# A change to a kernel

A Trainium2 kernel in raw Bass. Each change is traced through the code before it is run; then its result is given, and at the end why.

## The inputs

From the reference program:

~~~python
D_MODEL = 1024
BATCH = 1
SEQ = 512
DEPTH = 1
MIX_WIDTH = D_MODEL
HEAD_DIM = 64
N_HEADS = (MIX_WIDTH // 2) // HEAD_DIM
N_KV_HEADS = 2
ATTN_WIDTH = N_HEADS * HEAD_DIM
KV_WIDTH = N_KV_HEADS * HEAD_DIM
CONV_CH = MIX_WIDTH - ATTN_WIDTH
CONV_GROUPS = CONV_CH // HEAD_DIM
CONV_W = 31
IN_WIDTH = ATTN_WIDTH + 2 * KV_WIDTH + 2 * CONV_CH
Q_BLOCK = 128
GRID_W = 64
ROPE_THETA = 10000.0
ROPE_AXIS_DIM = HEAD_DIM // 2
N_KEYS = 128
N_EXPERTS = N_KEYS * N_KEYS
PEER_HEADS = 8
PEER_DQ = 256
PEER_TOPK = 16
TOKEN_CHUNK = 128
EPS = 1e-6
NORM_EPS = 1e-6
RWKV_HEAD = 64
RWKV_HEADS = D_MODEL // RWKV_HEAD
RWKV_DIM = RWKV_HEADS * RWKV_HEAD
DECAY_LORA = 64
ICLR_LORA = 64
GATE_LORA = 160
GN_EPS = 64e-5
RWKV_SPLIT = (RWKV_DIM, RWKV_DIM, RWKV_DIM, DECAY_LORA, ICLR_LORA, GATE_LORA)
RWKV_COLS = sum(RWKV_SPLIT)
NSA_HEAD = 64
NSA_HEADS = D_MODEL // NSA_HEAD
NSA_GROUPS = 4
NSA_HPG = NSA_HEADS // NSA_GROUPS
NSA_KV = NSA_GROUPS * NSA_HEAD
CMP_BLOCK = 32
SLC_BLOCK = 64
def setup_inputs(seed=0):
    out = dict(first_inputs(seed))
    for name, value in second_inputs(seed + 1).items():
        if name != "x":
            out[name + "_2"] = value
    return out
def setup_inputs(seed=0):
    import zlib
    import numpy as np
    out = dict(_drawn_inputs(seed))
    spreads = {}
    factors = {'q_norm_g': 7.224,
     'k_norm_g': 7.859,
     'conv_ln_b': 3.293,
     'rwkv_ln_b_2': 3.805,
     'cmp_pos_k_2': 8.0,
     'ffn_conv_b_2': 3.555}
    for name, (base, spread) in spreads.items():
        noise = np.random.default_rng([zlib.crc32(name.encode()), seed]).standard_normal(out[name].shape)
        drawn = base * np.exp(spread * noise) if base else spread * noise
        out[name] = __import__('jax').numpy.asarray(drawn.astype(out[name].dtype))
    for name, factor in factors.items():
        out[name] = (out[name] * factor).astype(out[name].dtype)
    return out
~~~

## The kernel

This version passes the check below. Parts that the changes do not touch are left out, as marked.

~~~python
import math
from contextlib import ExitStack
import numpy as np
import concourse.bass as bass
from concourse import mybir
F32 = mybir.dt.float32
BF16 = mybir.dt.bfloat16
U32 = mybir.dt.uint32
ALU = mybir.AluOpType
ACT = mybir.ActivationFunctionType
AX = mybir.AxisListType.X
P = 128
D = 1024
S = 512
NT = S // P
KD = D // P
# ... lines 17 to 27 left out
PH, TOPK, NKEYS = 8, 16, 128
# ... lines 29 to 68 left out
class Core:
    def __init__(self, nc, dram, ctx):
        self.nc, self.dram, self.ctx = nc, dram, ctx
        self.ps = ctx.enter_context(nc.psum_tensor("banks", [P, 8, 512], F32))
        self.sems = []
        self.kept_sems = []
    def sb(self, name, shape, dt=F32):
        return self.ctx.enter_context(self.nc.sbuf_tensor(name, shape, dt))
    def sem(self, name):
        self.sems.append(self.nc.alloc_semaphore(name))
        return self.sems[-1]
# ... lines 80 to 89 left out
def load_constants(k):
# ... lines 91 to 94 left out
    k.xl = k.sb("act_lo", [P, KD, S], BF16)
    k.room = k.sb("shared_room", [P, KD, S])
# ... lines 97 to 102 stand in the diff
        self.raw, self.hi, self.lo = raw, hi, lo
def new_slot(k, ctx, name):
# ... lines 105 to 107 left out
class First:
    def __init__(self, k, name, run, slot, sem=None):
        sem = sem or k.sem
        self.run, self.slot = run, slot
# ... lines 112 to 116 left out
        self.low_done = sem(f"{name}_first_lo_done")
    def load_quarter(self, sp, q):
        rows = self.quarters[q]
        for a, src in self.run.source(0):
            sp.dma_start(self.slot.raw[:, rows, a:a + src.shape[-1]], src[:, rows]).then_inc(self.landed[q], 16)
    def load(self, sp):
        for q in range(QS):
            self.load_quarter(sp, q)
    def high(self, act, q):
        rows, cols = self.quarters[q], slice(0, self.run.width)
        act.wait_ge(self.landed[q], 16 * len(self.run.source(0)))
        act.copy(self.slot.hi[:, rows, cols], self.slot.raw[:, rows, cols]).then_inc(self.high_done, 1)
# ... lines 129 to 133 left out
class TileNorm:
    def __init__(self, k, ctx, name, gain, banks, xn, first=None):
        def sb(part, shape):
            return ctx.enter_context(k.nc.sbuf_tensor(f"{name}_{part}", shape, F32))
        self.k, self.gain, self.banks, self.xn = k, gain, banks, xn
        self.first = first
        self.row = sb("gain_row", [P, D])
        self.st = sb("stats", [P, 4, NT])
        self.row_landed, self.squares, self.means, self.roots, self.inverted, self.scaled, self.turned, self.high_done, \
            self.low_done = [k.sem(f"{name}_{s}") for s in ("row_landed", "squares", "means", "roots", "inverted", "scaled",
                                                            "turned", "high_done", "low_done")]
    def tile(self, t):
# ... lines 146 to 151 stand in the diff
    def mean(self, dve, t):
        dve.wait_ge(self.squares, t + 1)
        dve.tensor_scalar(self.st[:, 1, t:t + 1], self.st[:, 0, t:t + 1], 1.0 / D, EPS, ALU.mult, ALU.add).then_inc(self.means, 1)
    def root(self, act, t):
        act.wait_ge(self.means, t + 1)
        act.activation(self.st[:, 2, t:t + 1], self.st[:, 1, t:t + 1], ACT.Sqrt).then_inc(self.roots, 1)
    def scale(self, dve, t):
# ... lines 159 to 163 left out
        for h in range(2):
            half = slice(h * 512, (h + 1) * 512)
# ... lines 166 to 177 left out
        bank = self.k.ps[:, self.banks(t, h), :].rearrange("p (c t) -> p c t", t=P)
        return self.k.xh[:, 4 * h:4 * h + 4, toks], self.k.xl[:, 4 * h:4 * h + 4, toks], bank
    def high(self, act, t):
        for h in range(2):
            hi, lo, bank = self.columns(t, h)
            act.wait_ge(self.turned, 2 * t + h + 1)
            act.copy(hi, bank).then_inc(self.high_done, 1)
# ... lines 185 to 189 left out
    def columns_ready(self, pe, d):
        pe.wait_ge(self.low_done, 2 * NT - 1 if d < 4 else 2 * NT)
class BankNorm:
    def __init__(self, k, ctx, name, gain, bank, tmp, junk):
        def sb(part, shape):
            return ctx.enter_context(k.nc.sbuf_tensor(f"{name}_{part}", shape, F32))
        self.k, self.gain, self.bank, self.tmp, self.junk = k, gain, bank, tmp, junk
        self.row = sb("gain_row", [P, D])
        self.st = sb("stats", [P, 6, NT])
        self.row_landed, self.squares, self.summed, self.means, self.roots, self.inverted, self.scaled, self.added = [
# ... lines 200 to 205 stand in the diff
    def mean(self, dve, t):
        st = self.st
# ... lines 208 to 211 left out
    def root(self, act, t):
        act.wait_ge(self.means, t + 1)
        act.activation(self.st[:, 4, t:t + 1], self.st[:, 3, t:t + 1], ACT.Sqrt).then_inc(self.roots, 1)
    def scale_and_add(self, dve, t):
# ... lines 216 to 220 left out
        halves = [slice(h * 512, (h + 1) * 512) for h in range(2)]
        for h, half in enumerate(halves):
# ... lines 223 to 226 left out
        for h, half in enumerate(halves):
            dve.wait_ge(self.scaled, 2 * t + h + 1)
            dve.tensor_tensor(self.k.x[:, t, half], self.tmp[:, t % 2, half], self.k.x[:, t, half], ALU.add
                              ).then_inc(self.added, 1)
class Chunks:
    def __init__(self, count, width, weights_stationary, source, take=None, acts=None, helper=None, helper_waits=None,
                 helper_frees=False, before=None, enter=None, rows=None, sums=None):
        self.count, self.width, self.stationary = count, width, weights_stationary
        self.source, self.take, self.acts = source, take, acts
        self.helper, self.helper_waits, self.helper_frees = helper, helper_waits, helper_frees
        self.before, self.enter = before, enter
# ... lines 238 to 244 stand in the diff
        first = First(k, name, runs[0], slots[0])
    plan = [(r, local) for r in runs for local in range(r.count)]
    total = len(plan)
    taken_by, helped_by = [0], [0]
    for r, _ in plan:
        taken_by.append(taken_by[-1] + (4 if r.take else 0))
        helped_by.append(helped_by[-1] + (4 if r.helper else 0))
    landed = [k.sem(f"{name}_landed{s}") for s in range(2)]
    hi_done, lo_done, ready, helped, taken = [k.sem(f"{name}_{s}") for s in ("hi_done", "lo_done", "bank_ready", "bank_helped",
                                                                             "bank_taken")]
    def weights(c):
        r, local = plan[c]
        slot = slots[c % 2]
        return [part[:, 0:r.rows(local), 0:r.width] for part in (slot.raw, slot.hi, slot.lo)]
    def bank(c, j):
        return ps[:, 4 * (c % 2) + j, :]
# ... lines 261 to 273 left out
    progress = Progress()
    progress.ready, progress.taken, progress.taken_by, progress.total = ready, taken, taken_by, total
    with nc.Block() as block:
# ... lines 277 to 286 left out
        def _(sp):
            def load(c):
                if c >= 2:
                    wait_low(sp, c - 2)
                raw, _, _ = weights(c)
                for a, src in plan[c][0].source(plan[c][1]):
# ... lines 293 to 295 left out
            if own:
                first.load(sp)
            if total > 1:
# ... lines 299 to 316 stand in the diff
        @block.scalar
        def _(act):
            def high(c):
                r, local = plan[c]
                raw, hi, _ = weights(c)
                pieces = len(r.source(local))
                act.wait_ge(landed[c % 2], 16 * pieces_before(c) + 16 * pieces)
# ... lines 324 to 331 stand in the diff
            def help_chunk(c):
                r, local = plan[c]
                if r.helper is None:
                    return
                for j in range(4):
                    act.wait_ge(ready, 4 * c + (j + 1))
                    if r.helper_waits is not None:
                        r.helper_waits(act, progress, c, local, j)
# ... lines 340 to 355 left out
            def low(c):
                raw, hi, lo = weights(c)
                dve.wait_ge(hi_done, c)
                dve.tensor_tensor(lo, raw, hi, ALU.subtract).then_inc(lo_done, 1)
# ... lines 360 to 386 left out
        def _(pe):
# ... lines 388 to 416 left out
            elif own:
                for q, rows in enumerate(first.quarters):
                    pe.wait_ge(first.low_done, q + 1)
                    for j in range(4):
                        m = rows_of_bank(0, j, rows)
                        if q == QS - 1:
                            m.then_inc(ready, 1)
            for c in range(1 if lead is not None or own else 0, total):
# ... lines 425 to 429 left out
class NormBetween:
    def __init__(self, norm):
# ... lines 432 to 437 stand in the diff
            norm.root(act, t)
            norm.high(act, t)
    def vector(self, dve, progress, take):
        norm = self.norm
        for t in range(NT):
            take(t)
# ... lines 444 to 454 left out
class PostBetween:
    def __init__(self, post, norm):
# ... lines 457 to 462 stand in the diff
        for t in range(NT):
# ... lines 464 to 497 stand in the diff
            sp.dma_start(self.k.dram["out"][t * P:(t + 1) * P, :], self.k.x[:, t, :]).then_inc(self.stored, 16)
        sp.wait_ge(self.stored, 16 * NT)
class FirstNorm:
    def __init__(self, k, norm, first):
        self.k, self.norm, self.first = k, norm, first
# ... lines 503 to 508 stand in the diff
            sp.dma_start(k.x[:, t, :], k.dram["x"][t * P:(t + 1) * P, :]).then_inc(self.x_landed[t], 16)
# ... lines 510 to 566 stand in the diff
    def source(local):
        return [(0, view[:, :, bass.ds(local * width + first, width)])]
    return source
NQK = NH + NKV
class MixIn:
    def __init__(self, k, ctx, qkv, ag):
        def sb(name, shape):
            return ctx.enter_context(k.nc.sbuf_tensor(name, shape, F32))
# ... lines 575 to 578 left out
        self.st = sb("qk_stats", [P, 4, NT, NQK])
# ... lines 580 to 587 left out
        self.count = 0
    def load(self, sp):
        sp.dma_start(self.rope[:], self.k.dram["rope"].rearrange("(t p) c -> p t c", p=P)).then_inc(self.loaded, 16)
        sp.dma_start(self.gains[:], self.k.dram["qk_gains"]).then_inc(self.loaded, 16)
    def link(self, dve, ins):
        self.count += 1
        ins.then_inc(self.steps, 1)
        dve.wait_ge(self.steps, self.count)
# ... lines 596 to 607 left out
        qk, st = self.qkv[:, :, 0:NQK * HD], self.st
# ... lines 609 to 616 left out
        t, qkv, st, sq, rope, rot = j, self.qkv, self.st, self.sq, self.rope, self.rot
# ... lines 618 to 625 left out
        for half in range(2):
# ... lines 627 to 642 left out
        def sb(name, shape, dt=F32):
            return stage.enter_context(nc.sbuf_tensor(name, shape, dt))
# ... lines 645 to 710 left out
                def link(ins):
                    mix.link(dve, ins)
# ... lines 713 to 867 left out
class EarlyColumns:
    def __init__(self, k, ctx, rows):
        def sb(name, shape, dt=F32):
            return ctx.enter_context(k.nc.sbuf_tensor(name, shape, dt))
        self.k = k
        self.keys = sb("keys", [P, 2, NKEYS])
        self.iota16 = sb("iota16", [P, TOPK])
# ... lines 875 to 894 left out
    def store(self, sp, i):
        sp.wait_ge(self.ge_done, i + 1)
        sp.dma_start(self.k.dram["early_gelu"][:, i, :], self.ge[:, i % 4, :]).then_inc(self.ge_stored[i % 4], 16)
# ... lines 898 to 903 left out
    def bank(self, i):
        return 4 + i % 4 if i < EARLY_PICKING else 6 + i % 2
# ... lines 906 to 928 left out
    def gelu(self, act, i):
        act.wait_ge(self.h_ready, i + 1)
# ... lines 931 to 936 stand in the diff
    with ExitStack() as stage:
        def sb(name, shape, dt=F32):
            return stage.enter_context(nc.sbuf_tensor(name, shape, dt))
        keys, iota16 = early.keys, early.iota16
        sc = sb("key_scores", [P, 2, NHH, NKEYS])
# ... lines 942 to 954 stand in the diff
        out = sb("picked", [P, 2, 3, PH * TOPK])
        flatf = sb("picked_rows_f", [P, 2, PH * TOPK])
# ... lines 957 to 959 left out
        sc_read = k.sem("keys_read")
# ... lines 961 to 966 left out
        with nc.Block() as block:
# ... lines 968 to 1031 left out
            def _(dve):
# ... lines 1033 to 1043 left out
                count = [0]
                def link(ins):
                    count[0] += 1
                    ins.then_inc(steps, 1)
                    dve.wait_ge(steps, count[0])
# ... lines 1049 to 1079 stand in the diff
                    gate = rows.gates[:] if t == 0 else out[:, slot, 2, :]
                    ins = dve.tensor_tensor(gate.rearrange("p (h k) -> p h k", k=TOPK), ex[:, slot],
                                            tot[:, 1, :].unsqueeze(2).to_broadcast([P, PH, TOPK]), ALU.mult)
                    if t == 0:
                        link(ins)
                        for f in range(2):
                            link(dve.scalar_tensor_tensor(flatf[:, f, :], out[:, slot, f, :], float(NKEYS), out[:, slot, 1 - f, :],
# ... lines 1087 to 1092 stand in the diff
    def __init__(self, k, ctx):
        def sb(name, shape, dt=F32):
            return ctx.enter_context(k.nc.sbuf_tensor(name, shape, dt))
# ... lines 1096 to 1100 left out
        self.first = sb("first_tile_normed", [P, D])
# ... lines 1102 to 1131 left out
        first = stage.enter_context(nc.sbuf_tensor("one_hot_first", [P, 2, NB // TI, NKEYS, TI], BF16))
# ... lines 1133 to 1137 left out
        halves = k.sem("picked_as_16")
# ... lines 1139 to 1145 left out
        stored = [k.sem(f"piece_stored{s}") for s in range(2)]
# ... lines 1147 to 1153 left out
                def store(c):
                    sp.wait_ge(kept, QUADS * c + QUADS)
                    sp.dma_start(k.dram["gates"][c], tab[:, c % 2]).then_inc(stored[c % 2], 16)
# ... lines 1157 to 1232 left out
    at0, end, out = d * DT, (d + 1) * DT, []
# ... lines 1234 to 1236 left out
        at0 = stop
# ... lines 1238 to 1243 left out
        def sb(name, shape, dt=F32):
            return stage.enter_context(nc.sbuf_tensor(name, shape, dt))
# ... lines 1246 to 1278 left out
        added = k.sem("gathered_row_added")
# ... lines 1280 to 1452 left out
class AfterExperts:
    def __init__(self, k, ctx, norm, first, xn):
        def sb(name, shape):
            return ctx.enter_context(k.nc.sbuf_tensor(name, shape, F32))
        self.k, self.norm, self.first, self.junk = k, norm, first, xn
        self.acc = sb("expert_sums", [P, KD, DT])
        self.row = sb("final_gain_row", [P, D])
        self.st = sb("final_stats", [P, 4, NT])
        self.row_landed, self.by_act, self.by_dve, self.turned, self.added, self.squares, self.means, self.roots, \
            self.inverted, self.scaled = [k.sem(f"final_{s}") for s in (
# ... lines 1463 to 1476 stand in the diff
            half = slice(h * 512, (h + 1) * 512)
            dve.wait_ge(self.turned, n + 1)
            dve.tensor_tensor(self.k.x[:, t, half], self.k.ps[:, SUM_BANKS[n], :], self.k.x[:, t, half], ALU.add
                              ).then_inc(self.added, 1)
    def square(self, act, t):
        if t >= 1:
            act.wait_ge(self.added, 2 * t)
        act.activation(self.junk[:, t, :], self.k.x[:, t, :], ACT.Square, accum_out=self.st[:, 0, t:t + 1]
                       ).then_inc(self.squares, 1)
    def mean(self, dve, t):
        dve.wait_ge(self.squares, t + 1)
        dve.tensor_scalar(self.st[:, 1, t:t + 1], self.st[:, 0, t:t + 1], 1.0 / D, EPS, ALU.mult, ALU.add).then_inc(self.means, 1)
    def root(self, act, t):
        act.wait_ge(self.means, t + 1)
        act.activation(self.st[:, 2, t:t + 1], self.st[:, 1, t:t + 1], ACT.Sqrt).then_inc(self.roots, 1)
    def scale(self, dve, t):
# ... lines 1493 to 1498 left out
    def square_scaled(self, act, t):
        act.wait_ge(self.scaled, t + 1)
# ... lines 1501 to 1506 stand in the diff
        self.root(act, 0)
# ... lines 1508 to 1557 stand in the diff
        norm = self.norm
        for n in range(2 * (NT - 1)):
# ... lines 1560 to 1562 left out
            for c in range(4):
                last = pe.transpose(self.k.ps[:, SUM_BANKS[n], c * P:(c + 1) * P],
# ... lines 1565 to 1576 stand in the diff
    return 4 + 2 * (t % 2) + h
def tail_banks(t, h):
    return 2 * t + h
class GateParts:
    RAW = 3
    def __init__(self, k, ctx, count):
        def sb(name, shape, dt=F32):
            return ctx.enter_context(k.nc.sbuf_tensor(name, shape, dt))
        self.k, self.count = k, count
        self.raw = sb("gate_parts_raw", [P, self.RAW, KD, P])
        self.parts = sb("gate_parts", [P, 2, 2, KD, P], BF16)
        self.landed = [k.sem(f"gate_parts_landed{n}") for n in range(self.RAW)]
        self.stored = [k.sem(f"gate_parts_stored{n}") for n in range(2)]
# ... lines 1590 to 1596 stand in the diff
        c, half = divmod(p, 2)
        first = RW_COLS + NSA_COLS + half * D + c * P
        sp.dma_start(self.raw[:, p % self.RAW], self.w_in[:, :, first:first + P]).then_inc(self.landed[p % self.RAW], 16)
    def high(self, act, p):
        act.wait_ge(self.landed[p % self.RAW], 16 * (p // self.RAW + 1))
        if p >= 2:
            act.wait_ge(self.stored[p % 2], 16 * (p // 2))
        act.copy(self.parts[:, p % 2, 0], self.raw[:, p % self.RAW]).then_inc(self.w_high, 1)
    def low(self, pool, p):
        pool.wait_ge(self.w_high, p + 1)
        pool.tensor_tensor(self.parts[:, p % 2, 1], self.raw[:, p % self.RAW], self.parts[:, p % 2, 0],
                           ALU.subtract).then_inc(self.w_low, 1)
# ... lines 1609 to 1614 stand in the diff
def block_one(k):
    nc = k.nc
    with ExitStack() as stage:
        qkv = stage.enter_context(nc.sbuf_tensor("qkv_tokens", [P, NT, QKV], F32))
        ag = stage.enter_context(nc.sbuf_tensor("glu_columns", [P, 2 * KC, S], F32))
        w = k.dram["w_in"]
        mix = MixIn(k, stage, qkv, ag)
        runs = [Chunks(2, QKV // 2, False, weight_columns(w, 0, QKV // 2), mix.squares, helper=mix.keep_qkv, helper_frees=True),
# ... lines 1623 to 1627 left out
        with ExitStack() as inner:
            xn = inner.enter_context(nc.sbuf_tensor("norm1_scaled", [P, NT, D], F32))
# ... lines 1630 to 1632 left out
            stream_product(k, "w_in", runs, [k.slot0, new_slot(k, inner, "w_in")], first=first, lead=lead, beside=mix.load,
                           along=lead.cols_in, zeroed=pads)
# ... lines 1635 to 1643 left out
    with ExitStack() as stage:
        sel = stage.enter_context(nc.sbuf_tensor("picked_columns", [P, 3, DT], F32))
        early = EarlyColumns(k, stage, rows)
        def along(sp, progress, lo_done):
# ... lines 1648 to 1651 left out
        with ExitStack() as inner:
            pq = inner.enter_context(nc.sbuf_tensor("peer_queries", [P, 2 * PH, S], F32))
            with ExitStack() as weights:
                xn = pq[:, 0:2 * NT, :].rearrange("p (t h) s -> p t (h s)", h=2)
                norm = TileNorm(k, weights, "norm2", "norm2_g", tail_banks, xn, first=rows.first[:])
                def columns_ready(pe, progress, local, j, d):
                    if local == 0 and j == 0 and d in (0, 4):
                        norm.columns_ready(pe, d)
                query_run = Chunks(4, 512, True, weight_columns(k.dram["peer_wq"], 0, 512),
# ... lines 1661 to 1667 stand in the diff
        run_experts(k, rows)
# ... lines 1669 to 1723 left out
    def __init__(self, eng, engine, sems):
        self.eng, self.engine, self.sems = eng, engine, sems
        self.tile, self.n = {}, {}
    def begin(self, part, j):
        self.tile[part], self.n[part] = j, 0
    def done(self, part, ins, name="-", hold=False):
# ... lines 1730 to 1735 left out
    def wait(self, part, engine, j, name, before=0):
# ... lines 1737 to 1740 left out
    turn(0, 0, invert=True, chained=False, prepare=True)
# ... lines 1742 to 1747 left out
        def sb(name, shape, dt=F32):
            return ctx.enter_context(k.nc.sbuf_tensor(name, shape, dt))
# ... lines 1750 to 1764 left out
        def sb(name, shape, dt=F32):
            return stage.enter_context(nc.sbuf_tensor(name, shape, dt))
# ... lines 1767 to 1783 left out
        L = sb("low", [P, 2, 2, NCH, P], BF16)
# ... lines 1785 to 1787 left out
        added = sb("added", [P, 2, 2, 2, NCH * HALF], BF16)
# ... lines 1789 to 1791 left out
        st = sb("state", [P, 2, P])
# ... lines 1793 to 1815 left out
        stored = [k.sem(f"rw_gates_stored{n}") for n in range(2)]
# ... lines 1817 to 2143 left out
                def root(j):
                    steps.wait("prepare", "tensor", j, "norm")
                    done(act.activation(nrm[:], ps[:, 0, :], ACT.Sqrt), "root")
# ... lines 2147 to 2473 left out
        self.stored = [k.sem(f"z_stored{n}") for n in range(3)]
# ... lines 2475 to 2479 left out
        def sb(name, shape):
            return ctx.enter_context(self.k.nc.sbuf_tensor(name, shape, F32))
# ... lines 2482 to 2486 left out
    def bank(self, p):
        return (2 if p < CAUSAL_FIRST else 6) + p % 2
# ... lines 2489 to 2493 left out
    def store(self, sp, p):
        sp.wait_ge(self.mixed, p + 1)
        rows = slice(0, self.width(p))
        sp.dma_start(self.k.dram["z"][p, rows], self.zout[rows, p % 3, :]).then_inc(self.stored[p % 3], 16)
# ... lines 2498 to 2554 left out
def nsa_projection(k, ctx, q, ckv, ks, kw, v, gl, cw, ri, ob):
    split = k.sem("nsa_in_split")
# ... lines 2557 to 2561 left out
    KC0, KS0, VS0, KW0, VW0, GL0 = (base + n for n in (1024, 1536, 1792, 2048, 2304, 2560))
    def halves(first, second, width):
        return lambda local: [(0, w[:, :, bass.ds(first(local), width)]), (width, w[:, :, bass.ds(second(local), width)])]
# ... lines 2565 to 2569 left out
    def take_compressed(dve, c, j, bank):
# ... lines 2571 to 2575 left out
    def take_keys(dve, c, j, bank):
# ... lines 2577 to 2585 left out
        for g in range(2):
            own = slice(g * HD, (g + 1) * HD)
# ... lines 2588 to 2591 left out
    def take_values(dve, c, j, bank):
        splits[0] += 1
        dve.tensor_copy(v[0][:, j, :], bank).then_inc(split, 1)
        dve.wait_ge(split, splits[0])
        return dve.tensor_tensor(v[1][:, j, :], bank, v[0][:, j, :], ALU.subtract)
    runs = [
# ... lines 2598 to 2606 stand in the diff
    lead = AfterExperts(k, ctx, norm, first, ob)
    def along(sp, progress, lo_done):
        sp.wait_ge(norm.turned, 2 * NT)
        cw.load(k, sp)
        sp.wait_ge(progress.ready, 4 * 5)
        for p in range(2):
            ri.load(sp, p)
# ... lines 2614 to 2619 left out
class CompressedTables:
    def __init__(self, k, ctx):
        self.tabs = ctx.enter_context(k.nc.sbuf_tensor("cmp_tables", [P, NT, 2, S], F32))
        self.landed = k.sem("cmp_tables_landed")
class Alibi:
    def __init__(self, k, ctx):
# ... lines 2626 to 2639 left out
        def sb(name, shape):
            return stage.enter_context(nc.sbuf_tensor(name, shape, F32))
# ... lines 2642 to 2743 left out
        def sb(name, shape):
            return stage.enter_context(nc.sbuf_tensor(name, shape, F32))
# ... lines 2746 to 2748 left out
        st = sb("cmp_stats", [P, 4, H])
# ... lines 2750 to 2802 left out
                def link(ins):
                    count[0] += 1
                    ins.then_inc(steps, 1)
                    dve.wait_ge(steps, count[0])
# ... lines 2807 to 2860 left out
        def sb(name, shape, dt=F32):
            return stage.enter_context(nc.sbuf_tensor(name, shape, dt))
# ... lines 2863 to 2871 left out
        both = sb("nsa_both", [P, NT, HD])
# ... lines 2873 to 2973 left out
                def link(ins):
                    count[0] += 1
                    ins.then_inc(steps, 1)
                    dve.wait_ge(steps, count[0])
# ... lines 2978 to 3024 left out
    turned, high, low, stored = [k.sem(f"nsa_out_{s}") for s in ("turned", "high", "low", "stored")]
# ... lines 3026 to 3053 left out
        self.count = 0
# ... lines 3055 to 3067 left out
        def link(ins):
            self.count += 1
            ins.then_inc(self.steps, 1)
            dve.wait_ge(self.steps, self.count)
        n = 4 * local + j
        own, theirs = self.sig[:, n, 0, :], self.other[:, n, :]
# ... lines 3074 to 3100 left out
        def link(ins):
            n[0] += 1
            ins.then_inc(self.steps, 1)
            dve.wait_ge(self.steps, self.NSTEP * c + n[0])
# ... lines 3105 to 3112 left out
        ins = dve.scalar_tensor_tensor(acc[:, j, :], zin[:, j, 0:S], vec(FCONV_AT, 3), acc[:, j, :], ALU.mult, ALU.add)
# ... lines 3114 to 3123 left out
        def sb(name, shape, dt=F32):
            return stage.enter_context(k.nc.sbuf_tensor(name, shape, dt))
# ... lines 3126 to 3139 left out
        post = BankNorm(k, stage, "mix_post", "norm_mix_post_2", lambda t, h: 4 * h + t, tmp, xn)
        norm = TileNorm(k, stage, "ffn_pre", "norm_ffn_pre_2", lambda t, h: 4 * h + t, xn)
# ... lines 3142 to 3176 left out
        def sb(name, shape, dt=F32, stage=mixing):
            return stage.enter_context(k.nc.sbuf_tensor(name, shape, dt))
# ... lines 3179 to 3314 left out
~~~

## The check

Each version is built for the chip and then run in the instruction-level simulator with its race detector on. The run must end, and the outputs must be finite and agree with the reference within bounds. A version can fail by a data race, a semaphore race, a deadlock, NaN or inf, wrong values, a read of memory that it has not written, or a refusal by the build. The simulator fills memory that was never written with NaN and refuses most reads of bytes that still belong to an earlier tile.

## Change 1, to the kernel above

~~~diff
--- before.py
+++ after.py
@@ -97,6 +97,7 @@
     k.oah = k.sb("shared_hi", [P, KD, S], BF16)
     k.oal = k.sb("shared_lo", [P, KD, S], BF16)
     k.slot0 = Slot(k.room[:], k.oah[:], k.oal[:])
+    k.ones1 = k.sb("one_a_row", [P, 1])
 QS = 4
 class Slot:
     def __init__(self, raw, hi, lo):
@@ -146,6 +147,8 @@
         return self.first if t == 0 and self.first is not None else self.xn[:, t, :]
     def load(self, sp):
         sp.dma_start(self.row[:], self.k.dram[self.gain].unsqueeze(0).to_broadcast([P, D])).then_inc(self.row_landed, 16)
+    def table(self, act):
+        act.activation(self.st[:, 2, 0:1], self.k.ones1[:], ACT.Sqrt)
     def square(self, act, t):
         act.activation(self.xn[:, t, :], self.k.x[:, t, :], ACT.Square,
                        accum_out=self.st[:, 0, t:t + 1]).then_inc(self.squares, 1)
@@ -200,6 +203,8 @@
             k.sem(f"{name}_{s}") for s in ("row_landed", "squares", "summed", "means", "roots", "inverted", "scaled", "added")]
     def load(self, sp):
         sp.dma_start(self.row[:], self.k.dram[self.gain].unsqueeze(0).to_broadcast([P, D])).then_inc(self.row_landed, 16)
+    def table(self, act):
+        act.activation(self.st[:, 4, 0:1], self.k.ones1[:], ACT.Sqrt)
     def square(self, act, t, h):
         act.activation(self.junk[:, t, h * 512:(h + 1) * 512], self.k.ps[:, self.bank(t, h), :], ACT.Square,
                        accum_out=self.st[:, h, t:t + 1]).then_inc(self.squares, 1)
@@ -238,7 +243,7 @@
         self.rows = rows or (lambda local: KD)
         self.sums = sums or (lambda local: (0, True, True))
 def stream_product(k, name, runs, slots, first=None, lead=None, tail=None, along=None, beside=None, zeroed=None,
-                   split=None, split_run=None):
+                   split=None):
     nc, ps = k.nc, k.ps
     own = first is None
     if own:
@@ -299,18 +304,20 @@
                 load(1)
             if beside is not None:
                 beside(sp)
+            if split is not None:
+                for p in range(split.RAW):
+                    split.load(sp, p)
             for c in range(2, total):
                 load(c)
-                if split is not None and plan[c] == (split_run, 1):
-                    for p in range(split.RAW):
-                        split.load(sp, p)
+                if split is not None:
+                    for p in split.beside_chunk(c - 2):
+                        split.pass_on(sp, p)
             if along is not None:
                 along(sp, progress, lo_done)
             if split is not None:
-                for p in range(split.count):
-                    split.store(sp, p)
-                    if p + split.RAW < split.count:
-                        split.load(sp, p + split.RAW)
+                for c in (total - 2, total - 1):
+                    for p in split.beside_chunk(c):
+                        split.pass_on(sp, p)
                 split.finish(sp)
             if tail is not None:
                 tail.sync(sp)
@@ -324,8 +331,8 @@
                 if c >= 2:
                     act.wait_ge(ready, 4 * (c - 1))
                 act.copy(hi, raw).then_inc(hi_done, 1)
-                if split is not None and r is split_run:
-                    for p in split.beside_chunk(local):
+                if split is not None:
+                    for p in split.beside_chunk(c):
                         split.high(act, p)
             def pieces_before(c):
                 return sum(len(plan[n][0].source(plan[n][1])) for n in range(1, c) if n % 2 == c % 2)
@@ -432,6 +439,7 @@
         self.norm = norm
     def scalar(self, act, progress, c):
         norm = self.norm
+        norm.table(act)
         for t in range(NT):
             act.wait_ge(progress.taken, progress.taken_by[c] + t + 1)
             norm.square(act, t)
@@ -457,6 +465,66 @@
         self.post, self.norm = post, norm
     def scalar(self, act, progress, c):
         post, norm = self.post, self.norm
+        def second_half(t):
+            act.wait_ge(progress.ready, 4 * c + t + 1)
+            post.square(act, t, 1)
+            post.root(act, t)
+        def again(t):
+            act.wait_ge(post.added, 2 * t + 2)
+            norm.square(act, t)
+            norm.root(act, t)
+        post.table(act)
+        for t in range(NT):
+            act.wait_ge(progress.ready, 4 * (c - 1) + t + 1)
+            post.square(act, t, 0)
+        second_half(0)
+        second_half(1)
+        again(0)
+        second_half(2)
+        again(1)
+        norm.high(act, 0)
+        second_half(3)
+        again(2)
+        norm.high(act, 1)
+        again(3)
+        norm.high(act, 2)
+        norm.high(act, 3)
+    def vector(self, dve, progress, take):
+        post, norm = self.post, self.norm
+        def own(t):
+            post.mean(dve, t)
+            post.scale_and_add(dve, t)
+        def again(t):
+            norm.mean(dve, t)
+            norm.scale(dve, t)
+        own(0)
+        own(1)
+        again(0)
+        own(2)
+        again(1)
+        norm.low(dve, 0)
+        own(3)
+        again(2)
+        norm.low(dve, 1)
+        again(3)
+        norm.low(dve, 2)
+        norm.low(dve, 3)
+    def tensor(self, pe, bank):
+        norm = self.norm
+        bank(0)
+        bank(1)
+        bank(2)
+        norm.turn(pe, 0)
+        bank(3)
+        for t in range(1, NT):
+            norm.turn(pe, t)
+class StoreTail:
+    def __init__(self, k, post):
+        self.k, self.post = k, post
+        self.stored = k.sem("result_stored")
+    def scalar(self, act, progress, c):
+        post = self.post
+        post.table(act)
         for t in range(NT):
             act.wait_ge(progress.ready, 4 * (c - 1) + t + 1)
             post.square(act, t, 0)
@@ -464,34 +532,13 @@
             act.wait_ge(progress.ready, 4 * c + t + 1)
             post.square(act, t, 1)
             post.root(act, t)
-            if norm is not None:
-                act.wait_ge(post.added, 2 * t + 2)
-                norm.square(act, t)
-                norm.root(act, t)
-                norm.high(act, t)
     def vector(self, dve, progress, take):
-        post, norm = self.post, self.norm
         for t in range(NT):
-            post.mean(dve, t)
-            if norm is not None and t >= 1:
-                norm.low(dve, t - 1)
-            post.scale_and_add(dve, t)
-            if norm is not None:
-                norm.mean(dve, t)
-                norm.scale(dve, t)
-        if norm is not None:
-            norm.low(dve, NT - 1)
+            self.post.mean(dve, t)
+            self.post.scale_and_add(dve, t)
     def tensor(self, pe, bank):
         for t in range(NT):
             bank(t)
-        if self.norm is not None:
-            for t in range(NT):
-                self.norm.turn(pe, t)
-class StoreTail(PostBetween):
-    def __init__(self, k, post):
-        super().__init__(post, None)
-        self.k = k
-        self.stored = k.sem("result_stored")
     def sync(self, sp):
         for t in range(NT):
             sp.wait_ge(self.post.added, 2 * t + 2)
@@ -503,6 +550,7 @@
         self.x_landed = [k.sem(f"x_landed{t}") for t in range(NT)]
         self.ident_landed = k.sem("ident_landed")
         self.cols_landed = k.sem("cols_landed")
+        self.one_set = k.sem("one_set")
     def sync(self, sp):
         k = self.k
         def tile(t):
@@ -510,57 +558,66 @@
         tile(0)
         self.norm.load(sp)
         sp.dma_start(k.ident[:], k.dram["ident"]).then_inc(self.ident_landed, 16)
-        tile(1)
         self.first.load_quarter(sp, 0)
         self.first.load_quarter(sp, 1)
-        tile(2)
+        tile(1)
         self.first.load_quarter(sp, 2)
         self.first.load_quarter(sp, 3)
+        tile(2)
         tile(3)
         sp.dma_start(k.cols[:], k.dram["cols"]).then_inc(self.cols_landed, 16)
     def cols_in(self, sp, progress, lo_done):
         sp.wait_ge(self.cols_landed, 16)
     def pool(self, pool):
-        for q in range(QS):
-            self.first.low(pool, q)
+        pool.memset(self.k.ones1[:], 1.0).then_inc(self.one_set, 1)
     def scalar(self, act, first):
         norm = self.norm
         def square(t):
             act.wait_ge(self.x_landed[t], 16)
             norm.square(act, t)
             norm.root(act, t)
+        act.wait_ge(self.one_set, 1)
+        norm.table(act)
         square(0)
-        square(1)
-        norm.high(act, 0)
         first.high(act, 0)
         first.high(act, 1)
-        square(2)
-        norm.high(act, 1)
+        norm.high(act, 0)
+        square(1)
         first.high(act, 2)
         first.high(act, 3)
+        norm.high(act, 1)
+        square(2)
+        norm.high(act, 2)
         square(3)
-        norm.high(act, 2)
         norm.high(act, 3)
     def vector(self, dve):
-        norm = self.norm
-        for t in range(NT):
+        norm, first = self.norm, self.first
+        norm.mean(dve, 0)
+        norm.scale(dve, 0)
+        first.low(dve, 0)
+        first.low(dve, 1)
+        norm.low(dve, 0)
+        norm.mean(dve, 1)
+        norm.scale(dve, 1)
+        first.low(dve, 2)
+        first.low(dve, 3)
+        norm.low(dve, 1)
+        for t in (2, 3):
             norm.mean(dve, t)
-            if t >= 2:
-                norm.low(dve, t - 2)
             norm.scale(dve, t)
-        norm.low(dve, NT - 2)
-        norm.low(dve, NT - 1)
+            norm.low(dve, t)
     def tensor(self, pe, weights_split, bank, ready):
         norm = self.norm
         pe.wait_ge(self.ident_landed, 16)
         norm.turn(pe, 0)
-        norm.turn(pe, 1)
-        weights_split()
+        pe.wait_ge(self.first.low_done, QS // 2)
         for t in range(NT):
             pe.wait_ge(norm.low_done, 2 * t + 2)
             bank(t, slice(0, KD // 2))
-            if t + 2 < NT:
-                norm.turn(pe, t + 2)
+            if t + 1 < NT:
+                norm.turn(pe, t + 1)
+            if t == 0:
+                weights_split()
             bank(t, slice(KD // 2, KD)).then_inc(ready, 1)
 def weight_columns(w, first, width):
     view = w.rearrange("(k p) n -> p k n", p=P)
@@ -931,6 +988,8 @@
         if i >= 4:
             act.wait_ge(self.ge_stored[i % 4], 16 * (i // 4))
         act.activation(self.ge[:, i % 4, :], self.k.ps[:, self.bank(i), 0:DT], ACT.Gelu_apprx_tanh).then_inc(self.ge_done, 1)
+PIECES = ((0, 0, 1, 16), (16, 1, 3, 8), (32, 3, 8, 4), (52, 8, 16, 1))
+CANDIDATES = 60
 def pick_experts(k, pq, sel, rows, early):
     nc, ps = k.nc, k.ps
     NHH = 2 * PH
@@ -942,13 +1001,18 @@
         sc2 = sb("key_scores_rest", [P, NHH, NKEYS])
         val = sb("key_best", [P, NHH, TOPK])
         idx = sb("key_best_at", [P, NHH, TOPK], U32)
-        idxf = sb("key_best_at_f", [P, NHH, TOPK])
-        cand = sb("pair_scores", [P, PH, TOPK * TOPK])
-        cand2 = sb("pair_scores_rest", [P, PH, TOPK * TOPK])
+        idx16 = sb("key_best_at_16", [P, 2, PH * TOPK, 2], BF16)
+        cand = sb("pair_scores", [P, PH, CANDIDATES])
+        cand2 = sb("pair_scores_rest", [P, PH, CANDIDATES])
         best = sb("pair_best", [P, PH, TOPK])
         pos = sb("pair_best_at", [P, PH, TOPK], U32)
-        half = sb("pair_halves", [P, 2, PH * TOPK], U32)
-        halff = sb("pair_halves_f", [P, 2, PH * TOPK])
+        posf = sb("pair_best_at_f", [P, PH * TOPK])
+        past = sb("pair_pieces_past", [P, 5, PH * TOPK])
+        shift = sb("pair_shifts", [P, 4, PH * TOPK], U32)
+        line = sb("pair_lines", [P, PH * TOPK])
+        half16 = sb("pair_halves_16", [P, 2, PH * TOPK], BF16)
+        iota256 = sb("iota_16_by_16", [P, TOPK, TOPK], BF16)
+        hits = sb("pair_hits", [P, 2, PH, TOPK, TOPK], BF16)
         top = sb("pair_shifted", [P, PH, TOPK])
         ex = sb("pair_exp", [P, 2, PH, TOPK])
         tot = sb("pair_sum", [P, 2, PH])
@@ -1049,31 +1113,62 @@
                 def tile(t, slot):
                     dve.wait_ge(kept, t + 1)
                     best_of(NHH, lambda m: sc[:, slot, m, :], sc2, val, idx, link)
-                    dve.tensor_copy(idxf[:], idx[:]).then_inc(sc_read, 1)
+                    at4 = idx[:].rearrange("p (h f) j -> p h f j", f=2)
+                    for f in range(2):
+                        ins = dve.tensor_copy(idx16[:, f].rearrange("p (h j) two -> p h j two", j=TOPK),
+                                              at4[:, :, f, :].unsqueeze(3).to_broadcast([P, PH, TOPK, 2]))
+                    ins.then_inc(sc_read, 1)
                     v4 = val[:].rearrange("p (h f) j -> p h f j", f=2)
-                    link(dve.tensor_tensor(cand[:].rearrange("p h (a b) -> p h a b", b=TOPK),
-                                           v4[:, :, 0, :].unsqueeze(3).to_broadcast([P, PH, TOPK, TOPK]),
-                                           v4[:, :, 1, :].unsqueeze(2).to_broadcast([P, PH, TOPK, TOPK]), ALU.add))
+                    for at0, a0, a1, width in PIECES:
+                        n = a1 - a0
+                        ins = dve.tensor_tensor(cand[:, :, at0:at0 + n * width].rearrange("p h (a b) -> p h a b", b=width),
+                                                v4[:, :, 0, a0:a1].unsqueeze(3).to_broadcast([P, PH, n, width]),
+                                                v4[:, :, 1, 0:width].unsqueeze(2).to_broadcast([P, PH, n, width]), ALU.add)
+                    link(ins)
                     best_of(PH, lambda m: cand[:, m, :], cand2, best, pos, link)
                     if t >= 1:
                         dve.wait_ge(expd, t)
                     dve.tensor_tensor(top[:], best[:], best[:, :, 0:1].to_broadcast([P, PH, TOPK]),
                                       ALU.subtract).then_inc(shifted, 1)
                     flat = pos[:].rearrange("p h k -> p (h k)")
-                    dve.tensor_scalar(half[:, 0, :], flat, 4, None, ALU.logical_shift_right)
-                    link(dve.tensor_scalar(half[:, 1, :], flat, 15, None, ALU.bitwise_and))
-                    link(dve.tensor_copy(halff[:], half[:]))
+                    link(dve.tensor_copy(posf[:], flat))
+                    dve.tensor_scalar(past[:, 0, :], posf[:], float(PIECES[1][0]), None, ALU.is_ge)
+                    dve.tensor_scalar(past[:, 1, :], posf[:], float(PIECES[2][0]), None, ALU.is_ge)
+                    link(dve.tensor_scalar(past[:, 2, :], posf[:], float(PIECES[3][0]), 2.0, ALU.is_ge, ALU.mult))
+                    dve.tensor_tensor(past[:, 3, :], past[:, 0, :], past[:, 1, :], ALU.add)
+                    link(dve.scalar_tensor_tensor(past[:, 4, :], past[:, 1, :], 4.0, past[:, 0, :], ALU.mult, ALU.add))
+                    link(dve.tensor_tensor(past[:, 3, :], past[:, 3, :], past[:, 2, :], ALU.add))
+                    dve.scalar_tensor_tensor(past[:, 4, :], past[:, 2, :], 19.5, past[:, 4, :], ALU.mult, ALU.add)
+                    link(dve.tensor_scalar(shift[:, 0, :], past[:, 3, :], -1.0, 4.0, ALU.mult, ALU.add))
+                    link(dve.tensor_tensor(shift[:, 1, :], flat, shift[:, 0, :], ALU.logical_shift_right))
+                    dve.tensor_copy(line[:], shift[:, 1, :])
+                    link(dve.tensor_tensor(shift[:, 2, :], shift[:, 1, :], shift[:, 0, :], ALU.logical_shift_left))
+                    dve.tensor_tensor(half16[:, 0, :], line[:], past[:, 4, :], ALU.subtract)
+                    link(dve.tensor_tensor(shift[:, 3, :], flat, shift[:, 2, :], ALU.bitwise_xor))
+                    link(dve.tensor_copy(half16[:, 1, :], shift[:, 3, :]))
                     if t >= 3:
                         dve.wait_ge(taken, t - 2)
-                    i4 = idxf[:].rearrange("p (h f) j -> p h f j", f=2)
-                    for f, buf in ((0, cand), (1, cand2)):
-                        hit = buf[:].rearrange("p h (a b) -> p (h a) b", b=TOPK)
-                        link(dve.tensor_tensor(hit, halff[:, f, :].unsqueeze(2).to_broadcast([P, PH * TOPK, TOPK]),
-                                               iota16[:].unsqueeze(1).to_broadcast([P, PH * TOPK, TOPK]), ALU.is_equal))
-                        hit4 = buf[:].rearrange("p h (a b) -> p h a b", b=TOPK)
-                        link(dve.tensor_tensor(hit4, hit4, i4[:, :, f, :].unsqueeze(2).to_broadcast([P, PH, TOPK, TOPK]),
-                                               ALU.mult))
-                        link(dve.tensor_reduce(out[:, slot, f, :], hit, AX, ALU.add))
+                    for f in range(2):
+                        ins = dve.tensor_tensor(hits[:, f],
+                                                half16[:, f, :].rearrange("p (h k) -> p h k", k=TOPK).unsqueeze(2).to_broadcast(
+                                                    [P, PH, TOPK, TOPK]),
+                                                iota256[:].unsqueeze(1).to_broadcast([P, PH, TOPK, TOPK]), ALU.is_equal)
+                    link(ins)
+                    for f in range(2):
+                        hit = hits[:, f].rearrange("p h j (k two) -> p (h j) k two", two=2)
+                        ins = dve.tensor_tensor(hit, hit, idx16[:, f].unsqueeze(2).to_broadcast([P, PH * TOPK, TOPK // 2, 2]),
+                                                ALU.mult)
+                    link(ins)
+                    n = TOPK // 2
+                    while n > 1:
+                        for f in range(2):
+                            ins = dve.tensor_tensor(hits[:, f, :, 0:n, :], hits[:, f, :, 0:n, :], hits[:, f, :, n:2 * n, :], ALU.add)
+                        link(ins)
+                        n //= 2
+                    for f in range(2):
+                        ins = dve.tensor_tensor(out[:, slot, f, :].rearrange("p (h k) -> p h k", k=TOPK),
+                                                hits[:, f, :, 0, :], hits[:, f, :, 1, :], ALU.add)
+                    link(ins)
                     dve.wait_ge(expd, t + 1)
                     link(dve.tensor_reduce(tot[:, 0, :], ex[:, slot], AX, ALU.add))
                     link(dve.reciprocal(tot[:, 1, :], tot[:, 0, :]))
@@ -1087,6 +1182,7 @@
                                                           ALU.mult, ALU.add))
                         ins = dve.tensor_copy(rows.index[:], flatf[:])
                     ins.then_inc(picked, 1)
+                link(dve.tensor_copy(iota256[:], iota16[:].unsqueeze(2).to_broadcast([P, TOPK, TOPK])))
                 for t in range(NT):
                     tile(t, t % 2)
 class ExpertRows:
@@ -1463,14 +1559,11 @@
                 "row_landed", "kept_even", "kept_odd", "turned", "added", "squares", "means", "roots", "inverted", "scaled")]
         self.flat = self.acc[:].rearrange("p d t -> p (d t)")
     def sync(self, sp):
-        self.first.load_quarter(sp, 0)
         sp.dma_start(self.row[:], self.k.dram["final_g"].unsqueeze(0).to_broadcast([P, D])).then_inc(self.row_landed, 16)
         self.norm.load(sp)
-        for q in range(1, QS):
-            self.first.load_quarter(sp, q)
+        self.first.load(sp)
     def pool(self, pool):
-        for q in range(QS):
-            self.first.low(pool, q)
+        pass
     def add(self, dve, t):
         for h in range(2):
             n = 2 * (t - 1) + h
@@ -1501,6 +1594,7 @@
         self.norm.square(act, t)
     def scalar(self, act, first):
         norm = self.norm
+        norm.table(act)
         self.square(act, 0)
         for b in (0, 2, 4):
             act.copy(self.flat[:, b * 512:(b + 1) * 512], self.k.ps[:, b, :]).then_inc(self.by_act, 1)
@@ -1508,50 +1602,54 @@
         self.square(act, 1)
         self.root(act, 1)
         self.square_scaled(act, 0)
+        norm.root(act, 0)
         first.high(act, 0)
-        norm.root(act, 0)
         first.high(act, 1)
+        norm.high(act, 0)
+        self.square_scaled(act, 1)
         self.square(act, 2)
+        first.high(act, 2)
         self.root(act, 2)
-        self.square_scaled(act, 1)
-        norm.high(act, 0)
-        first.high(act, 2)
         norm.root(act, 1)
         first.high(act, 3)
+        norm.high(act, 1)
+        self.square_scaled(act, 2)
         self.square(act, 3)
         self.root(act, 3)
-        self.square_scaled(act, 2)
-        norm.high(act, 1)
         norm.root(act, 2)
+        norm.high(act, 2)
         self.square_scaled(act, 3)
-        norm.high(act, 2)
         norm.root(act, 3)
         norm.high(act, 3)
     def vector(self, dve):
-        norm = self.norm
+        norm, first = self.norm, self.first
         for b in (1, 3, 5):
             dve.tensor_copy(self.flat[:, b * 512:(b + 1) * 512], self.k.ps[:, b, :]).then_inc(self.by_dve, 1)
         self.mean(dve, 0)
         self.add(dve, 1)
         self.scale(dve, 0)
         self.mean(dve, 1)
+        norm.mean(dve, 0)
+        norm.scale(dve, 0)
+        self.scale(dve, 1)
+        first.low(dve, 0)
+        first.low(dve, 1)
+        norm.low(dve, 0)
         self.add(dve, 2)
-        norm.mean(dve, 0)
-        self.scale(dve, 1)
-        norm.scale(dve, 0)
+        first.low(dve, 2)
+        self.add(dve, 3)
         self.mean(dve, 2)
-        self.add(dve, 3)
         norm.mean(dve, 1)
+        norm.scale(dve, 1)
+        first.low(dve, 3)
+        norm.low(dve, 1)
         self.scale(dve, 2)
-        norm.low(dve, 0)
-        norm.scale(dve, 1)
         self.mean(dve, 3)
         norm.mean(dve, 2)
+        norm.scale(dve, 2)
         self.scale(dve, 3)
-        norm.low(dve, 1)
-        norm.scale(dve, 2)
+        norm.low(dve, 2)
         norm.mean(dve, 3)
-        norm.low(dve, 2)
         norm.scale(dve, 3)
         norm.low(dve, 3)
     def tensor(self, pe, weights_split, bank, ready):
@@ -1565,12 +1663,14 @@
                                     self.acc[:, 4 * h + c, t * P:(t + 1) * P], self.k.ident[:])
             last.then_inc(self.turned, 1)
         norm.turn(pe, 0)
-        weights_split()
+        pe.wait_ge(self.first.low_done, QS // 2)
         for t in range(NT):
             pe.wait_ge(norm.low_done, 2 * t + 2)
             bank(t, slice(0, KD // 2))
             if t + 1 < NT:
                 norm.turn(pe, t + 1)
+            if t == 0:
+                weights_split()
             bank(t, slice(KD // 2, KD)).then_inc(ready, 1)
 SUM_BANKS = [0, 1, 2, 3, 6, 7]
 def lead_banks(t, h):
@@ -1590,7 +1690,7 @@
         self.w_high, self.w_low = [k.sem(f"gate_parts_{s}") for s in ("high", "low")]
         self.w_in = k.dram["w_in_2"].rearrange("(k p) n -> p k n", p=P)
     def beside_chunk(self, c):
-        return {1: range(0, 2), 2: range(2, 8), 3: range(8, self.count)}.get(c, ())
+        return {1: range(0, 6), 3: range(6, 8), 4: range(8, 12), 5: range(12, self.count)}.get(c, ())
     def load(self, sp, p):
         if p >= self.RAW:
             sp.wait_ge(self.w_low, p - self.RAW + 1)
@@ -1609,6 +1709,10 @@
     def store(self, sp, p):
         sp.wait_ge(self.w_low, p + 1)
         sp.dma_start(self.k.dram["gate_parts"][p], self.parts[:, p % 2]).then_inc(self.stored[p % 2], 16)
+    def pass_on(self, sp, p):
+        self.store(sp, p)
+        if p + self.RAW < self.count:
+            self.load(sp, p + self.RAW)
     def finish(self, sp):
         for n in range(2):
             sp.wait_ge(self.stored[n], 16 * (self.count // 2))
@@ -1661,7 +1765,7 @@
                                    lambda eng, c, j, bank: eng.tensor_copy(pq[:, 4 * c + j, :], bank),
                                    before=columns_ready, enter=NormBetween(norm))
                 stream_product(k, "w_out", [out_run, query_run], [k.slot0, new_slot(k, weights, "w_out")], first=ahead,
-                               beside=norm.load, along=along, split=GateParts(k, weights, 2 * KD), split_run=query_run)
+                               beside=norm.load, along=along, split=GateParts(k, weights, 2 * KD))
             pick_experts(k, pq, sel, rows, early)
         spread_gates(k, sel, rows, early)
     with experts:
@@ -2598,9 +2702,9 @@
         Chunks(1, 512, False, halves(lambda c: VS0, lambda c: VW0, 256), take_values),
         Chunks(2, 512, True, halves(lambda c: base + 512 * c, lambda c: base + 256 + 512 * c, 256), take_q),
         Chunks(1, 512, True, halves(lambda c: KS0, lambda c: KW0, 256), take_keys),
+        Chunks(1, 512, True, halves(lambda c: KC0, lambda c: KC0 + 256, 256), take_compressed),
         Chunks(1, 48, False, halves(lambda c: GL0, lambda c: GL0 + 24, 24),
                lambda dve, c, j, bank: dve.tensor_copy(gl[:, j, :], bank[:, 0:48])),
-        Chunks(1, 512, True, halves(lambda c: KC0, lambda c: KC0 + 256, 256), take_compressed),
     ]
     norm = TileNorm(k, ctx, "mix_pre", "norm_mix_pre_2", lead_banks, ob)
     first = First(k, "nsa_in", runs[0], k.slot0)
~~~

### Trace

1. The hunks in order.
 - `k.ones1`, SBUF [P,1] F32; `TileNorm.table` and `BankNorm.table` write `st[:,2,0:1]` and `st[:,4,0:1]` on ScalarE.
 - `stream_product`: `split_run` goes; the sync queue and ScalarE use `beside_chunk(c)` with the global chunk number; `pass_on` stores, then loads.
 - `NormBetween.scalar` calls `table`; `PostBetween` is reordered; `StoreTail` stands alone.
 - `FirstNorm`: new `one_set`; lows move from Pool to VectorE; the tensor order changes.
 - `pick_experts`: 60 candidates in four pieces, bf16 hits.
 - `AfterExperts`: lows move to VectorE; the last two `nsa_projection` runs swap.

2. Who writes `ones1` before the first read? `pool.memset(self.k.ones1[:], 1.0).then_inc(self.one_set, 1)`; ScalarE does `act.wait_ge(self.one_set, 1)` before `norm.table(act)`. Later tables run in later blocks on the same ScalarE queue, after that wait. Closed.

3. Does `table` race on `st`? In `TileNorm` it writes `st[:,2,0:1]`, and `root(act,0)` writes the same bytes later on ScalarE. VectorE reads them after `roots`. Two ScalarE writes to one address stand with `square` and the `means` wait between them. In-order ScalarE is stated by the Trainium skill's TensorE page as strict FIFO. `root(0)` waits on VectorE's `means`, which waits on ScalarE's `squares`, an increment of the later `square(0)`. `BankNorm` has the same shape with column 4. Closed.

4. GateParts counts. `count` = 2*KD = 16, RAW = 3. Total is out_run's count plus 4. `beside_chunk`: 1: 0..5, 2: none, 3: 6,7, 4: 8..11, 5: 12..15. Is total at least 6? The out_run is defined on omitted lines; w_out has D = 1024 output columns, so two 512-wide chunks give total 6. The sync queue walks c=2..5 calling `beside_chunk(c-2)`: 0, 1, 2, 3, then 4 and 5. All 16 parts pass.

5. Deadlock in this order. The sync queue loads parts 0..2, then load(2), load(3); after load(3), `pass_on` runs for 0..5. `store(0)` waits `w_low>=1`, needing `high(act,0)`, issued by ScalarE after chunk 1's hi copy, which needs only landed chunk 1 (no ready wait at c=1). `load(3)` waits `w_low>=1`. high(p) waits `stored[p%2]` at 16*(p//2): p=2 needs store 0, issued. high(3) needs landed[0]=32 from load part 3, issued after store(0). load(2) waits for low of chunk 0, which belongs to the first split; load(3) waits for low of chunk 1, which waits hi_done, already issued before `high`. Then load(4) waits low(2), whose high waits `ready >= 4*(2-1)`: PE finishing chunk 0. That needs banks and weights only. After it `pass_on` of 1..: for c=4 the set is `beside_chunk(2)`, empty. At load(5): low(3), then `pass_on` 6,7, whose high sits after chunk 3's hi. Then `along`, then 4 and 5.

6. Does `along` for this product block the sync queue on something needing parts 8..15? ScalarE after chunk 4's hi does high(8..11). high(8) waits `stored[0]>=64`, stores 0,2,4,6, issued. landed[2] of part 8 comes from `pass_on(5)`. So part 8 is loaded. high(9) needs landed[0]=64, from load 9 in `pass_on(6)`; high(10) needs landed[1]=64 from `pass_on(7)`, and `stored[0]>=80`, which is store(8), after `along`. So ScalarE blocks at high(10) in chunk 4 until `along` ends on the sync queue. Before, the stores also followed `along`, with highs 8..15 in the last chunk. What does `along` wait on? Its lines are left out (1648 to 1651). Before, in the query chunk 1 (global c=3), `high(2..7)`: part 2 needs `stored[0]>=16`, store after `along`; so ScalarE blocked even at global chunk 3 until `along` finished. The old `along` therefore could not depend on anything after chunk 3's hi on ScalarE, and the new block is later. That closes the ordering for `along`.

7. Pool order: `low(pool,p)` is called from omitted lines, with either `split_run` or a count loop. If it used `split_run` the removed parameter would be a name error; the diff shows no edit there, so it loops over the count. high(2..5) waits on Pool lows through `w_low`; parts buffers: high(2) overwrites parts slot 0 after store(0), which followed low(0). Raw slot reuse is held by `w_low`. Pool helping ScalarE is not shown. Closed on printed lines.

8. `split.load` for parts 0..2 now comes earlier; their buffers live in `weights`, allocated before the block. Their `w_in` slots are not shared. Closed.

9. `NormBetween`: `table` before `progress.taken` wait; `st` is local. `PostBetween.scalar`: `second_half(2)` waits ready 4c+3, PE `bank(2)` issued before `norm.turn(pe,0)`. `turn(0)` waits scaled of tile 0, needing VectorE `again(0)`, after own(1), needing ScalarE second_half(1), then ScalarE again(0). PE issued bank(0..2) first. Does `turn(0)` overwrite banks of post? The banks are 4h+t: t=0 uses 0 and 4. Post tile 0 is read by `own(0)`, before scale(0). bank(3) is untouched at 3 and 7. ScalarE second_half(3) waits bank(3), after turn(0), needing scale(0), which comes after norm root(0) in again(0), earlier on ScalarE. VectorE: own(2) needs second_half(2): fine. `norm.low(0)` needs high(0), after again(1) on ScalarE, which needs added 4 from own(1): fine. `own(3)` needs second_half(3), before again(2). VectorE again(2) needs ScalarE again(2), which needs own(2). No cycle.

10. `again(t)` squares into `norm.xn[:,t]`, while `junk` of post is also xn: `post.square` writes junk tile t on ScalarE, same queue, with waits between through `added`. `tmp[:, t%2]`: own(2) reuses tmp slot 0 after own(0)'s add on VectorE; the previous order had the same neighbours plus waits. own(1) and again(0) stand between, and again(0) waits squares whose ScalarE `added` wait covers own(0). For own(3): again(1) does it for own(1). `mean` waits increment thresholds t+1 in tile order; order stays monotonic.

11. `FirstNorm`. VectorE `first.low` q waits high_done q+1 from ScalarE: high(0),(1) come after root(0), which needs mean(0), first on VectorE. norm.high(0) waits turned 2, from PE turn(0), which needs scale(0). VectorE low(0) then mean(1); ScalarE square(1) follows high(0). PE: turn(0), waits first.low_done>=2, norm.low_done>=2, bank(0, first half of rows), turn(1). `weights_split()` for all quarters comes after turn(1): turn(1) needs scale(1), before low(2). ScalarE high(2) follows root(1). Fine. Does bank(0) with t=0 first half read quarters 0 and 1? KD=8, QS=4, quarters of 2 rows: rows 0..3. Yes. Turn banks `lead_banks` 4+2(t%2)+h: 4 to 7; turn(2) reuses 4,5 after norm.low(0), waited. Turn(3) reuses tile 1's 6,7 after low_done>=6. Closed.

12. `AfterExperts` vector order. ScalarE: square(2) needs added 4, VectorE add(2), placed after norm.low(0); ScalarE norm.high(0) and square_scaled(1) come before square(2). norm.low(0) needs norm.high(0), turned by PE turn(0), after its six sum transposes. VectorE add(1) waits turned 2; sum banks 6,7 for n=4,5 against `lead_banks` 4,5 for turn(0): disjoint. Turn(1) uses banks 6,7, where sums for tile 3 sit; VectorE add(3) reads them. PE turn(1) follows scale(1), which is VectorE after add(3). bank(0) on PE, t=0, writes accumulate bank 0, after norm.low_done>=2. SUM_BANKS[0..3] = 0,1,2,3 hold tile 1 and tile 2 sums. add(1) reads 0,1; add(2) reads 2,3, after norm.low(0). bank(0) writes bank 0: clear. bank(1) waits low_done>=4, after add(2), add(3). Banks 2,3 wait later. Before turn(1), bank 0 only. Closed.

13. ScalarE progress: high(2) after square(2); VectorE first.low(2) after add(2). square(3) needs added 6, add(3). VectorE mean(2) needs squares 3. ScalarE norm.root(1) needs norm.mean(1), needing norm square(1) in `square_scaled(1)`, needing scaled 2. VectorE norm.scale(1) waits root(1). ScalarE square_scaled(2) after norm.high(1): needs turn(1), needs scale(1). VectorE scale(2) after low(1), root(2) done. mean(3) waits squares 4: square(3) after square_scaled(2), scale(2) issued. norm.mean(2) waits square_scaled(2). norm.scale(2) waits norm.root(2). scale(3) waits root(3), before it. ScalarE norm.high(2) before square_scaled(3); turn(2) needs scale(2) and low_done>=4, issued. No cycle.

14. `pick_experts` arithmetic. Pieces: 16, 2x8=16, 5x4=20, 8x1=8; total 60. Pairs in the top 16 satisfy (a+1)(b+1)<=16: a=0 b<16; a=1,2 b<8; a=3..7 b<4; a=8..15 b<1 (9*2=18). Covered. Row: line = pos>>shift, shift 4,3,2,0. Piece 1: 16>>3=2, a=1, subtract 1. Piece 2: 32>>2=8, a=3, subtract 5: past4 = 4+1. Piece 3: 52-8=44; 2*19.5=39+5=44. Right. Remainder: pos xor (line<<shift): 18>>3=2,<<3=16, xor 2. Right.

15. Column b: `hits` sum of bf16 products: index at most 127, exact. Pairwise adds of a one-hot are exact. Views: `hits[:,f]` is [P,PH,j=16,k=16]; half16 unsqueezed at 2 spreads over j; iota256[j,k]=j. hits[h,j,k]=(half[h,k]==j); multiplied by idx16[(h j)]. Sum over j. Right. The pair dims merge legally. Does the build's low-precision check fire? It does not concern these, which are `tensor_tensor`.

16. Unlinked neighbours. `past[:,4]` is written linked, then `past[:,3]` linked, then `past[:,4]` in-place without a link of its own, next link follows on the next op; `steps` on the later VectorE op, in-order completion on that engine. `past[:,3]` before: unlinked, followed by a linked op. `line` follows the same form. `iota256` reads `iota16`, whose load must be waited: the wait is among omitted lines 1033 to 1043, before `link`. idx16 is read by `expd`-free VectorE only. ScalarE writes `ex`, unaffected. u32 shift with tensor amounts: `shift[:,0]` U32 converted from float, legal elementwise.

17. Space: removed idxf 1 KiB, cand and cand2 16 KiB, half/halff 2 KiB; added hits 8 KiB, cands 3.75 KiB and about 6.5 KiB of small parts. It shrinks slightly.

18. Swapped runs: compressed moves to chunk 4 and gates to chunk 5. `sp.wait_ge(progress.ready, 4 * 5)` then `ri.load` for p=0,1 presumed chunks 0..4 done. The total is 1+2+1+1+1=6, so 20 is still reachable. Does ri's memory overlap something the later chunk uses? Gate slot uses 48 columns only, taking into `gl`; ckv is now taken at chunk 4. The location of ri's buffers is unprinted. `take_compressed` has no counter on `split`, so the swap keeps the counts consistent.

19. Forecast. No printed line gives a cycle or an unordered access. The riskiest new access is PE's bank 0 write in `AfterExperts.tensor` against the sums, closed by `pe.wait_ge(norm.low_done, 2 * t + 2)` after `self.add(dve, 1)`. A pass is expected.

Verdict before the run: it passes the check (chance of passing: 77 in 100).

### Result

The version passed the check. It also gave the right result on a Trainium2 chip.

## Why change 1 passed

A near version failed with a data race:

~~~text
PsumBankConflict: PSUM bank conflict (core 0): PE WRITE(banks) and the earlier DVE READ(banks) both use PSUM bank 6, partitions 0-31, and nothing orders them: the earlier instruction is DVE instruction #1947 and engine PE is only synchronized with DVE instructions through #1944.
Prior Instruction I-10861 : DVE TensorTensor wait:S[final_turned]>=5 out=[dt.float32@x_tokens_set+3072:[[4096, 128], [1, 512]]] in=[dt.float32@banks_set+3072:[[4096, 128], [1, 512]], dt.float32@x_tokens_set+3072:[[4096, 128], [1, 512]]] op=AluOpType.add  update:S[final_added]++1
[cut]
~~~

From that version to this one:

~~~diff
--- before.py
+++ after.py
@@ -1638,9 +1638,9 @@
         self.add(dve, 2)
         first.low(dve, 2)
+        self.add(dve, 3)
         self.mean(dve, 2)
         norm.mean(dve, 1)
         norm.scale(dve, 1)
         first.low(dve, 3)
-        self.add(dve, 3)
         norm.low(dve, 1)
         self.scale(dve, 2)
~~~

The tightest place is PSUM banks 6 and 7 in `AfterExperts`. `SUM_BANKS = [0, 1, 2, 3, 6, 7]` puts the sums of tile 3 there (n = 4 and 5). `return 4 + 2 * (t % 2) + h` sends `norm.turn(pe, 1)` to the same two banks.

No printed PE wait names `added`. What holds the transpose back is its need for the scaled tile 1; that wait itself is in left-out lines. VectorE now runs `self.add(dve, 3)` before `norm.scale(dve, 1)`, so a PE that has seen tile 1 scaled is also behind both bank reads.

In the near version `self.add(dve, 3)` stood after `norm.scale(dve, 1)` and `first.low(dve, 3)`. Its message shows the VectorE read waiting for `S[final_turned]>=5`, which is n = 4, bank 6. PE is synchronized only through #1944, while the read is #1947. The PE instruction is not named; it is likely `norm.turn(pe, 1)`, h = 0. The kernel before the change also had `self.add(dve, 3)` ahead of `norm.scale(dve, 1)`.

The deciding rule comes from the message and the PSUM skill page: two engines on one bank and quadrant need an order between them.

The trace in hindsight. The forecast was right. Step 12 decided it: "PE turn(1) follows scale(1), which is VectorE after add(3)". The near run confirms that this order is needed.

Step 6 is false in "in the query chunk 1 (global c=3), `high(2..7)`": the old map gave 2..7 to local chunk 2, global 4. Its "ScalarE blocked even at global chunk 3" falls too; that block also came in chunk 4. So the conclusion that the old `along` could not depend on anything after chunk 3's hi does not follow: the old order allowed a dependence on chunk 4's hi copy. The new block also stands after that copy, so the ordering for `along` still holds.

Step 19 is false in calling PE's bank 0 write a new access: the write and its `pe.wait_ge(norm.low_done, 2 * t + 2)` are unchanged lines. It also missed that the near version's fault lay in banks 6 and 7, which step 12 had covered.

Step 17 is false in "about 6.5 KiB" and "It shrinks slightly": the small parts are 7680 bytes, 7.5 KiB, so 19.25 KiB replace 19 KiB, a growth of 256 bytes.

Steps 4, 6, 7, 16 and 18 rested on left-out lines: out_run, `along`, the Pool loop, the `iota16` wait, the buffers of `ri`. The pass settles these for this version.

To carry over. When VectorE work is reordered around a scale that releases a PE transpose, list the PSUM banks the transpose writes and check that every VectorE read of those banks stands before the increment PE waits for.
